# A change to a kernel

A Trainium2 kernel in raw Bass. Each change is traced through the code before it is run; then its result is given, and at the end why.

## The inputs

From the reference program:

~~~python
D_MODEL = 1024
BATCH = 1
SEQ = 256
DEPTH = 2
CHUNK = 64
BRANCH_W = 512
N_BRANCH = 3
EPS = 1e-6
SG_BLOCK = 128
SG_GROUPS = 4
SG_GROUP_W = BRANCH_W // SG_GROUPS
MLA_HEADS = 8
MLA_NOPE = 64
MLA_ROPE = 32
MLA_QK = MLA_NOPE + MLA_ROPE
MLA_V = 64
MLA_Q_RANK = 256
MLA_KV_RANK = 128
ROPE_THETA = 10000.0
Q_BLOCK = 128
GLA_HEADS = 4
GLA_DK = 64
GLA_DV = 128
GLA_GATE_RANK = 16
GLA_TAU = 16.0
SPLITS = (BRANCH_W, BRANCH_W, BRANCH_W,
          MLA_Q_RANK, MLA_KV_RANK, MLA_ROPE, MLA_HEADS * MLA_V,
          GLA_HEADS * GLA_DK, GLA_HEADS * GLA_DK, GLA_HEADS * GLA_DV,
          GLA_GATE_RANK, GLA_HEADS * GLA_DV,
          N_BRANCH * D_MODEL)
IN_COLS = sum(SPLITS)
DEPTH_2 = 1
HEAD_DIM = 64
GRID_W = 64
N_MEM = 256
NA_HEADS = 6
NA_WIN_ROWS = 8
NA_WIN_COLS = 16
ML_HEADS = 4
ML_CHUNK = 64
GDN_HEADS = 6
GDN_CHUNK = 64
CONV_K = 5
N_DIR = 2
XA_HEADS = 4
XA_HEAD_DIM = D_MODEL // XA_HEADS
D_FF = 4 * D_MODEL
NA_WIDTH = NA_HEADS * HEAD_DIM
def setup_inputs(seed=0):
    out = dict(first_inputs(seed))
    for name, value in second_inputs(seed + 1).items():
        if name != "x":
            out[name + "_2"] = value
    return out
def setup_inputs(seed=0):
    import zlib
    import numpy as np
    out = dict(_drawn_inputs(seed))
    spreads = {}
    factors = {'sg_ln_g': 8.0,
     'sg_ln_b': 8.0,
     'sg_b': 7.864,
     'mla_cq_g': 8.0,
     'mla_ckv_g': 8.0,
     'mla_q_g': 8.0,
     'mla_k_g': 8.0,
     'gla_o_g': 5.069,
     'norm_mix_w_2': 3.162,
     'na_rel_bias_2': 8.0,
     'ml_i_bias_2': 64.0,
     'ml_norm_w_2': 28.445,
     'gdn_norm_w_2': 8.0,
     'norm_xa_w_2': 8.0,
     'norm_mem_w_2': 8.0,
     'norm_ffn_w_2': 11.812,
     'norm_out_w_2': 8.13}
    for name, (base, spread) in spreads.items():
        noise = np.random.default_rng([zlib.crc32(name.encode()), seed]).standard_normal(out[name].shape)
        drawn = base * np.exp(spread * noise) if base else spread * noise
        out[name] = jnp.asarray(drawn.astype(out[name].dtype))
    for name, factor in factors.items():
        out[name] = (out[name] * factor).astype(out[name].dtype)
    return out
~~~

## The kernel

This version passes the check below. Parts that the changes do not touch are left out, as marked.

~~~python
from contextlib import ExitStack
import numpy as np
import concourse.bass as bass
from concourse import mybir
from concourse.alu_op_type import AluOpType as ALU
F32 = mybir.dt.float32
I32 = mybir.dt.int32
I8 = mybir.dt.int8
ACT = mybir.ActivationFunctionType
X = mybir.AxisListType.X
P = 128
S = 256
T = S // P
D = 1024
KD = D // P
BANK = 512
EPS = 1e-6
NEG = -1e30
DEPTH = 2
CH = 64
COL_U, COL_V, COL_Z = 0, 512, 1024
COL_CQ, COL_CKV, COL_KR, COL_ZB = 1536, 1792, 1920, 1952
COL_QC, COL_KC, COL_VC, COL_GC, COL_ZC, COL_GATE = 2464, 2720, 2976, 3488, 3504, 4016
MH, MQK, NOPE, ROPE = 8, 96, 64, 32
HALF = ROPE // 2
THETA = 10000.0
GH, GDK, GDV, GRANK, GTAU = 4, 64, 128, 16, 16.0
GELU_C = float(np.sqrt(2.0 / np.pi))
SLOTS1 = [(COL_CQ, 416, 1), (COL_ZB, 512, 1), (COL_U, 512, 1), (COL_V, 512, 1), (COL_Z, 512, 1),
          (COL_QC, 512, 1), (COL_GC, 528, 2), (COL_VC, 512, 1)]
NGATE = 6
BRANCHES = (1, 0, 2)
SC = [(0, 0, 8), (1, 0, 4), (1, 4, 4)]
TWO_PI = 2.0 * np.pi
PI_A = 6.28125
PI_B = float(np.float32(np.round((TWO_PI - PI_A) * 2.0 ** 22) / 2.0 ** 22))
PI_C = float(np.float32(TWO_PI - PI_A - PI_B))
ROUND = float(1.5 * 2 ** 23)
NH, HD, GW = 6, 64, 64
MLH = 4
GNH = 6
TAPS = 5
C_MLQ, C_MLK, C_MLV, C_MLO, C_MLI, C_MLF = 1152, 1408, 1664, 1920, 2176, 2184
C_GDQ, C_GDZ = 2192, 3344
SHIFT = C_GDZ - C_GDQ
K_GDZ, K_GDB, K_GDA = C_GDQ, C_GDQ + 384, C_GDQ + 396
SLOTS2 = [(C_GDQ, 512), (C_GDQ + 512, 512), (C_GDQ + 1024, 128)]
SLOTS2T = [(2048, 144, 2048), (C_GDZ, 408, K_GDZ), (0, 512, 0), (512, 512, 512), (1024, 512, 1024), (1536, 512, 1536)]
XH, XD = 4, 256
FF = 4096
SLOT_W = KD * 528
RING = 3
R_NORM, R_MIX, R_XA, R_MEM, R_FFN, R_CQ, R_CKV, R_SGB, R_CONV, R_END = 0, 16, 24, 32, 40, 48, 52, 54, 62, 107
def bc(ap, pos, n):
    dims = [list(d) for d in ap.ap]
    dims.insert(pos, [0, n])
    return bass.AP(tensor=ap.tensor, offset=ap.offset, ap=dims)
def build(nc, A, out):
    ctx = ExitStack()
    with ctx:
        def sb(name, shape, dt=F32):
            return ctx.enter_context(nc.sbuf_tensor(name, shape, dt))
        sems = {}
        made = {}
        def ev(name):
            if name not in sems:
                sems[name] = ctx.enter_context(nc.semaphore(name))
            return sems[name]
        def done(eng, ins, name):
            if isinstance(name, tuple):
                sem, value = name
            else:
                made[name] = made.get(name, 0) + 1
                sem, value = ev(name), made[name]
            ins.then_inc(sem, 1)
            eng.wait_ge(sem, value)
# ... lines 77 to 81 left out
        arena = sb("arena", [P, 23488])
        tiny = sb("tiny", [P, 544])
        ident = sb("ident", [P, P])
        blk = sb("blk", [P, P])
        causal = sb("causal", [P, 2, P])
        ones = sb("ones", [P, P])
        sel = sb("sel", [6, 6, P])
        cols = sb("cols", [P, R_END])
        rin = sb("rin", [P, 32])
# ... lines 91 to 93 left out
        posi = sb("posi", [P, T], I32)
        posf = sb("posf", [P, T])
        freq = sb("freq", [P, HALF])
        trig = sb("trig", [P, 2, T, HALF])
# ... lines 98 to 101 left out
        gdec = sb("gdec", [P, 4])
        level = sb("level", [P, 2, 6, P], I8)
        psum = ctx.enter_context(nc.psum_tensor("psum", [P, 8, BANK], F32))
        def at(where, off, *shape):
            n = int(np.prod(shape))
            ap = where[:, off:off + n]
            if len(shape) == 1:
                return ap
            names = "abcde"[:len(shape)]
            return ap.rearrange("p (%s) -> p %s" % (" ".join(names), " ".join(names)),
                                **dict(zip(names[1:], shape[1:])))
        proj = at(proj_all, 0, T, COL_GATE)
        gate = at(arena, 0, T, 3 * D)
        RA, RB, RC, PB = 6144, 9216, 13312, 17408
# ... lines 116 to 118 left out
        pT = at(arena, RB, 3, MH, P)
        tmp = at(arena, RC, 3072)
        mv = at(arena, RC + 3072, T, MH * NOPE)
        yT = at(arena, RB, 3, 4, S)
        sgw = at(arena, PB, 4, P)
# ... lines 124 to 132 left out
        bgate = at(arena, PB + 5440, 512)
        rows = at(arena, PB + 5952, P)
        N_LAYER_DMA = 11
        N_ROWS_DMA = 9
        N_SECOND_DMA = 30
        merged = at(arena, RA, T, D)
        cn = at(xn, 0, T, 384)
        cT = at(xn, 768, 3, S)
        glrT = at(xn, 0, S)
        gl_la = at(xn, 1024, T, 256)
        gl_b = at(xn, 1536, T, 256)
        gl_qk = at(arena, RA, T, 512)
        gl_ks = at(arena, RA + 1024, T, 256)
# ... lines 146 to 149 left out
        gl_att = at(arena, RB + 1024, T, 4, P)
        gl_o = at(arena, RC, T, 512)
        gl_sq = at(arena, RC + 1024, T, 512)
        proj2 = at(proj_all, 0, T, 2600)
        gd = at(proj_all, 5200, T, 1152)
# ... lines 155 to 159 left out
        PC = 22656
# ... lines 161 to 225 left out
        def open_bank(pe, name, n=1):
            if turn[0] % 8 + n > 8:
                turn[0] += 8 - turn[0] % 8
            b = turn[0] % 8
            turn[0] += n
            for lead, use in sorted({last[c] for c in range(b, b + n) if last[c]}):
                pe.wait_ge(bank_free[lead], use)
            uses[b] += 1
            for c in range(b, b + n):
                last[c] = (b, uses[b])
            assert name not in where, name
            where[name] = (b, uses[b])
            return bank_view(b, n)
        def bank_view(b, n):
            return psum[:, b, :] if n == 1 else psum[:, b:b + n, :].rearrange("p b n -> p (b n)")
        def filled(ins, name):
            ins.then_inc(bank_full[where[name][0]], 1)
        def full(eng, name, n=1):
            b, u = where[name]
            eng.wait_ge(bank_full[b], u)
            return bank_view(b, n)
        def copied(eng, *names):
            for b in sorted({where[n][0] for n in names}):
                eng.wait_ge(bank_free[b], max(where[n][1] for n in names if where[n][0] == b))
        def free(name):
            return bank_free[where[name][0]], where[name][1]
        slots = []
        release = []
        def slot_done(name):
            release.append((bank_full[where[name][0]], where[name][1]))
        def w_cols(w, c0, n):
            slots.append((w[:, c0:c0 + n].rearrange("(k p) n -> p k n", p=P), KD, n))
        def w_rows(w, r0):
            slots.append((w[r0:r0 + 4 * P, :].rearrange("(k p) n -> p k n", p=P), 4, D))
        for l in range(DEPTH):
# ... lines 261 to 286 left out
        def _(pe):
# ... lines 288 to 290 left out
            def take_slot():
                k = used[0]
                used[0] += 1
                pe.wait_ge(ev(f"ring_full{k % RING}"), 16 * (k // RING + 1))
                _, kd, n = slots[k]
                return ring[:, k % RING, 0:kd * n].rearrange("p (k n) -> p k n", n=n)
            def norm_T(i):
                for t in range(T):
                    pe.wait_ge(ev("xn_ready"), T * i + t + 1)
                    for h in range(2):
                        b = open_bank(pe, ("xT", i, t, h))
                        for k in range(4):
                            c = t * D + (4 * h + k) * P
                            m = turn_(b[:, k * P:(k + 1) * P], xn[:, c:c + P], ident[:, :])
                        filled(m, ("xT", i, t, h))
                copied(pe, *[("xT", i, t, h) for t in range(T) for h in range(2)])
            def gemm_cols(tag, lhs, parts=1, bias=None):
                w = take_slot()
                n = w.shape[2] // parts
# ... lines 310 to 335 left out
            def gemm_T(tag, rhs, pairs):
                w = take_slot()
                for g in range(pairs):
                    b = open_bank(pe, (*tag, g))
                    for f in range(2):
                        for k in range(KD):
                            c = (2 * g + f) * P
                            m = mm(b[:, f * S:(f + 1) * S], w[:, k, c:c + P], rhs[:, k, :], start=(k == 0), stop=(k == KD - 1))
                    filled(m, (*tag, g))
                slot_done((*tag, pairs - 1))
            def rows_T(tag, src):
                for t in range(T):
                    for h in range(2):
                        b = open_bank(pe, (*tag, t, h))
                        for k in range(4):
                            m = turn_(b[:, k * P:(k + 1) * P], src[:, t, (4 * h + k) * P:(4 * h + k + 1) * P], ident[:, :])
                        filled(m, (*tag, t, h))
                copied(pe, *[(*tag, t, h) for t in range(T) for h in range(2)])
            pe.wait_ge(ev("const_ready"), 1)
            pe.wait_ge(ev("rows_in"), 16 * N_ROWS_DMA)
            b = open_bank(pe, "cols")
            filled(turn_(b[:, 0:R_END], rows[0:R_END, :], ident[0:R_END, 0:R_END]), "cols")
            for l in range(DEPTH):
                def p1(i):
                    gemm_cols(("p1", l, i), hT, parts=SLOTS1[i][2])
                def gates(i):
                    gemm_cols(("gate", l, i), hT, bias=i)
# ... lines 363 to 403 left out
                    filled(m, ("sc", l, j))
                b = open_bank(pe, ("glrT", l))
                copied(pe, ("p1", l, 6, 0, 0), ("p1", l, 6, 1, 0))
                for t in range(T):
                    m = turn_(b[0:GRANK, t * P:(t + 1) * P], proj[:, t, COL_GC:COL_GC + GRANK], ident[:, :])
                filled(m, ("glrT", l))
                gates(0)
                copied(pe, ("glrT", l))
                b = open_bank(pe, ("gg", l))
                for t in range(T):
                    mm(b[:, t * 256:(t + 1) * 256], glrT[0:GRANK, t * P:(t + 1) * P], wgu[0:GRANK, :], start=True, stop=False)
                    m = mm(b[:, t * 256:(t + 1) * 256], ones[0:1, :], bgu[0:1, :], start=False, stop=True)
                filled(m, ("gg", l))
# ... lines 417 to 433 left out
                pe.wait_ge(ev("la_ready"), l + 1)
                for name, mat in (("gb", causal[:, 0, :]), ("gbl", blk[:, :])):
                    b = open_bank(pe, (name, l))
                    for t in range(T):
# ... lines 438 to 440 left out
                for n in range(1, 3):
                    r = CH * (n % 2)
                    for pr in range(2):
                        c = BANK * (n - 1) + pr
                        m = mm(b[:, c:c + 1], gl_la[r:r + CH, n // 2, pr * P:(pr + 1) * P], ones[r:r + CH, 0:1],
                               start=True, stop=True)
                filled(m, ("gdec", l))
# ... lines 448 to 525 left out
            def turns(name, pieces, rows_=P):
                b = open_bank(pe, name)
                for k, piece in enumerate(pieces):
                    m = turn_(b[0:rows_, k * P:(k + 1) * P], piece, ident[:, :])
                filled(m, name)
            def p2(i):
                gemm_cols(("p2", i), hT)
# ... lines 533 to 699 left out
            GROUPS = [(t, d, z) for t in range(T) for d in range(2) for z in range(2)]
# ... lines 701 to 704 left out
                def product(g):
                    t, d, z = g
                    copied(pe, ("inv0", *g) if k == 1 else ("ty", k - 1, *g))
                    b = open_bank(pe, ("tx", k, *g))
                    for r in range(3):
                        i = 3 * z + r
                        m = mm(b[:, r * P:(r + 1) * P], gd_a[:, t, d, i, :], gd_inv[0][:, t, d, i, :], start=True, stop=True)
                    filled(m, ("tx", k, *g))
# ... lines 713 to 835 left out
        def _(dve):
            V = nc.vector
            def v(ins, name="dve"):
                done(dve, ins, name)
            asked = [0]
            def rsqrt():
                asked[0] += 1
                dve.wait_ge(ev("rs_out"), asked[0])
            def normalise(i, src=None):
                src = x if src is None else src
                dve.wait_ge(ev("ssq_ready"), 2 * (i + 1))
                v(V.tensor_scalar(rin[:, 0:2], ssq[:, 0:2], 1.0 / D, EPS, ALU.mult, ALU.add), "rs_in")
                rsqrt()
                for t in range(T):
                    v(V.tensor_scalar(xn[:, t * D:(t + 1) * D], src[:, t, :], rout[:, t:t + 1], None, ALU.mult), "xn_ready")
            def add_x(tag):
                for t in range(T):
                    for h in range(2):
                        b = full(dve, (*tag, t, h))
                        dst = x[:, t, h * BANK:(h + 1) * BANK]
                        v(V.tensor_tensor(dst, dst, b, ALU.add), free((*tag, t, h)))
            def turned(i, r0, dst):
                for t in range(T):
                    for h in range(2):
                        n = ("xT", i, t, h)
                        b = full(dve, n).rearrange("p (k n) -> p k n", k=4)
                        v(V.tensor_tensor(dst[:, 4 * h:4 * h + 4, t * P:(t + 1) * P], b,
                                          bc(cols[:, r0 + 4 * h:r0 + 4 * h + 4], 2, P), ALU.mult), free(n))
            dve.wait_ge(ev("const_ready"), 1)
            dve.wait_ge(ev("pos_in"), 16)
            v(V.tensor_copy(posf[:, :], posi[:, :]))
            ang = at(tmp, 0, T, HALF)
            ang1 = tmp[:, 0:T * HALF]
            kk = tmp[:, 64:64 + T * HALF]
            for t in range(T):
                v(V.tensor_scalar(ang[:, t, :], freq[:, :], posf[:, t:t + 1], None, ALU.mult))
            v(V.tensor_scalar(kk, ang1, float(1.0 / TWO_PI), None, ALU.mult))
            v(V.tensor_scalar(kk, kk, ROUND, None, ALU.add))
            v(V.tensor_scalar(kk, kk, -ROUND, None, ALU.add))
            for part in (PI_A, PI_B, PI_C):
                v(V.scalar_tensor_tensor(out=ang1, in0=kk, scalar=-part, in1=ang1, op0=ALU.mult, op1=ALU.add))
            v(V.tensor_scalar(ang1, ang1, 3.1415925, -3.1415925, ALU.min, ALU.max))
            v(V.tensor_scalar(kk, ang1, -1.0, None, ALU.mult))
            v(V.tensor_tensor(kk, kk, ang1, ALU.max))
            v(V.tensor_scalar(kk, kk, -1.0, float(np.pi / 2), ALU.mult, ALU.add), "angle_ready")
            dve.wait_ge(ev("trig_ready"), 1)
            v(V.tensor_copy(cols[:, :], full(dve, "cols")[:, 0:R_END]), free("cols"))
            for l in range(DEPTH):
                normalise(l)
                turned(l, R_NORM + KD * l, hT)
                dve.wait_ge(ev("cssq_ready"), l + 1)
                v(V.tensor_scalar(rin[:, 0:2], ssq[:, 4:6], 1.0 / 256, EPS, ALU.mult, ALU.add))
                v(V.tensor_scalar(rin[:, 2:4], ssq[:, 6:8], 1.0 / 128, EPS, ALU.mult, ALU.add), "rs_in")
                rsqrt()
                for t in range(T):
                    v(V.tensor_scalar(cn[:, t, 0:256], proj[:, t, COL_CQ:COL_CQ + 256], rout[:, t:t + 1], None, ALU.mult))
                for t in range(T):
                    ins = V.tensor_scalar(cn[:, t, 256:384], proj[:, t, COL_CKV:COL_CKV + 128], rout[:, 2 + t:3 + t], None,
                                          ALU.mult)
                    v(ins, "cn_ready" if t else "dve")
                for t in range(T):
                    n = ("cT", l, t)
                    b = full(dve, n)
                    v(V.tensor_tensor(cT[:, 0:2, t * P:(t + 1) * P], b[:, 0:256].rearrange("p (k n) -> p k n", k=2),
                                      bc(cols[:, R_CQ + 2 * l:R_CQ + 2 * l + 2], 2, P), ALU.mult))
                    v(V.tensor_scalar(cT[:, 2, t * P:(t + 1) * P], b[:, 256:384], cols[:, R_CKV + l:R_CKV + l + 1], None,
                                      ALU.mult), free(n))
                for t in range(T):
# ... lines 904 to 907 left out
                qk2 = at(arena, RA, 2 * T * MH, MQK)
                v(V.tensor_reduce(ssq[:, 0:32], at(tmp, 0, 32, MQK), X, ALU.add))
                v(V.tensor_scalar(rin[:, :], ssq[:, 0:32], 1.0 / MQK, EPS, ALU.mult, ALU.add), "rs_in")
                rsqrt()
                v(V.tensor_tensor(qk2, qk2, bc(rout[:, :], 2, MQK), ALU.mult))
                for t in range(T):
                    for z in range(2):
                        dst = qk[:, t, z * MH:(z + 1) * MH, :]
                        v(V.tensor_tensor(dst, dst, bc(qk_g[:, z, :], 1, MH), ALU.mult))
                n = 2 * MH * HALF
                for t in range(T):
                    x1, x2 = qk[:, t, :, NOPE:NOPE + HALF], qk[:, t, :, NOPE + HALF:MQK]
                    cos, sin = bc(trig[:, 0, t, :], 1, 2 * MH), bc(trig[:, 1, t, :], 1, 2 * MH)
                    r = [at(tmp, k * n, 2 * MH, HALF) for k in range(4)]
                    v(V.tensor_tensor(r[0], x1, cos, ALU.mult))
                    v(V.tensor_tensor(r[1], x2, sin, ALU.mult))
# ... lines 924 to 927 left out
                uv = proj[:, :, 0:1024]
                th = at(tmp, 0, T, 1024)
                dve.wait_ge(ev("uvsq_ready"), l + 1)
                v(V.tensor_scalar(th, th, 0.044715, 1.0, ALU.mult, ALU.add))
# ... lines 932 to 934 left out
                zz = proj[:, :, COL_Z:COL_Z + 512]
                tz = at(tmp, 2048, T, 512)
                v(V.scalar_tensor_tensor(out=zz, in0=tz, scalar=1.0, in1=zz, op0=ALU.add, op1=ALU.mult), "tmp_free")
                for t in range(T):
                    v(V.bn_stats(stat[:, t, 0:6], proj[:, t, COL_V:COL_V + 512]))
                    v(V.bn_aggr(stat[:, t, 6:8], stat[:, t, 0:6]))
                v(V.tensor_scalar(rin[:, 0:2], stat[:, :, 7], 4 * EPS, None, ALU.add), "rs_in")
                rsqrt()
                for t in range(T):
# ... lines 944 to 950 left out
                for j, (t, h0, hn) in enumerate(SC):
                    n = P * (t + 1)
                    copied(dve, ("sc", l, j))
                    s3 = sc[:, j, :].rearrange("p (h n) -> p h n", n=n)
                    v(V.memset(s3[0:CH, :, n - CH:n], NEG))
                    v(V.tensor_reduce(smax[:, 0:hn], s3, X, ALU.max))
                    v(V.tensor_tensor(s3, s3, bc(smax[:, 0:hn], 2, n), ALU.subtract), "s_ready")
                for j, (t, h0, hn) in enumerate(SC):
# ... lines 959 to 965 left out
                b = full(dve, n).rearrange("p (t n) -> p t n", t=T)
                v(V.tensor_scalar(gl_la, b, 0.0, None, ALU.min), free(n))
                v(V.tensor_tensor(gl_la, gl_la, gl_b, ALU.subtract), "la_ready")
                for t in range(T):
                    n = ("pv", l, t)
                    b = full(dve, n).rearrange("p (h n) -> p h n", h=MH)
                    v(V.tensor_tensor(at(tmp, t * 512, MH, NOPE), b, bc(ssum[:, t * MH:(t + 1) * MH], 2, NOPE), ALU.mult), free(n))
                zb = proj[:, :, COL_ZB:COL_ZB + 512]
                zc = proj[:, :, COL_ZC:COL_ZC + 512]
                dve.wait_ge(ev("zb_ready"), l + 1)
                tb = at(tmp, 1024, T, 512)
                v(V.scalar_tensor_tensor(out=zb, in0=tb, scalar=1.0, in1=zb, op0=ALU.add, op1=ALU.mult))
                v(V.tensor_tensor(zb, zb, at(tmp, 0, T, 512), ALU.mult), "y0_ready")
                tc = at(tmp, 2048, T, 512)
                v(V.scalar_tensor_tensor(out=zc, in0=tc, scalar=1.0, in1=zc, op0=ALU.add, op1=ALU.mult))
                qc, kc = proj[:, :, COL_QC:COL_QC + 256], proj[:, :, COL_KC:COL_KC + 256]
                dve.wait_ge(ev("ge_ready"), l + 1)
                v(V.scalar_tensor_tensor(out=gl_qk[:, :, 0:256], in0=gl_e, scalar=GDK ** -0.5, in1=qc, op0=ALU.mult,
                                         op1=ALU.mult))
                v(V.tensor_tensor(gl_qk[:, :, 256:512], gl_e2, kc, ALU.mult))
                b = full(dve, ("gbl", l)).rearrange("p (t n) -> p t n", t=T)
                v(V.tensor_tensor(gl_b, b, gl_b, ALU.subtract), free(("gbl", l)))
# ... lines 988 to 999 left out
                for t in range(T):
                    n = ("gatt", l, t)
                    b = full(dve, n, 2)
                    for z in range(2):
                        ins = V.tensor_tensor(gl_att[:, t, 2 * z:2 * z + 2, :],
                                              b[:, z * BANK:z * BANK + 256].rearrange("p (h n) -> p h n", h=2),
                                              bc(causal[:, 0, :], 1, 2), ALU.mult)
                        v(ins, free(n) if z else "dve")
                n = ("sgT", l)
                b = full(dve, n).rearrange("p (g n) -> p g n", g=4)
                v(V.tensor_copy(sgwT[:, :, :], b))
                v(V.memset(sgwT[CH:P, :, 0:CH], 0.0), free(n))
                for t in range(T):
                    n = ("sv", l, t)
                    b = full(dve, n)
                    for g in range(4):
                        u = proj[:, t, g * P:(g + 1) * P]
                        c = R_SGB + 4 * l + g
                        last_one = (t, g) == (T - 1, 3)
                        v(V.scalar_tensor_tensor(out=u, in0=b[:, g * P:(g + 1) * P], scalar=cols[:, c:c + 1], in1=u,
# ... lines 1020 to 1029 left out
                v(V.tensor_scalar(rin[:, 0:8], ssq[:, 0:8], 1.0 / GDV, EPS, ALU.mult, ALU.add), "rs_in")
# ... lines 1031 to 1055 left out
                def tap(k):
                    c = R_CONV + 9 * k + j
                    return cols[:, c:c + 1]
# ... lines 1059 to 1204 left out
                v(V.tensor_scalar(rin[:, 0:T * heads], ssq[:, 0:T * heads], 1.0 / HD, EPS, ALU.mult, ALU.add), "rs_in")
# ... lines 1206 to 1222 left out
            v(V.tensor_scalar(rin[:, 0:24], ssq[:, 0:24], 4 * EPS, None, ALU.add), "rs_in")
# ... lines 1224 to 1273 left out
            GROUPS = [(t, d, z) for t in range(T) for d in range(2) for z in range(2)]
# ... lines 1275 to 1324 left out
            for t in range(T):
                for g in range(2):
                    n = ("xs", t, g)
                    b = full(dve, n).rearrange("p (h n) -> p h n", h=2)
                    v(V.tensor_reduce(smax[:, 0:2], b, X, ALU.max))
                    v(V.tensor_tensor(x_s[:, t, 2 * g:2 * g + 2, :], b, bc(smax[:, 0:2], 2, S), ALU.subtract), free(n))
            for t in range(T):
# ... lines 1332 to 1336 left out
            normalise(5)
            turned(5, R_FFN, hT)
            for i in range(16):
                copied(dve, ("f1", i // 2, i % 2))
# ... lines 1341 to 1349 left out
        def _(act):
            AC = nc.scalar.activation
            def a(ins, name="act"):
                done(act, ins, name)
            def quad(tag):
                return [(*tag, t, h) for t in range(T) for h in range(2)]
            def squares(src=None):
                src = x if src is None else src
                for t in range(T):
                    a(AC(tmp[:, 0:D], src[:, t, :], ACT.Square, accum_out=ssq[:, t:t + 1]), "ssq_ready")
            def copy_out(name, dst, n, shape=None, scale=1.0, func=ACT.Copy, rows_=P, banks=1):
                b = full(act, name, banks)[0:rows_, 0:n]
                if shape:
                    b = b.rearrange("p (a b) -> p a b", a=shape)
                a(AC(dst, b, func, scale=scale), free(name))
            act.wait_ge(ev("angle_ready"), 1)
            a(AC(trig[:, 1, :, :], at(arena, RC, T, HALF), ACT.Sin))
            a(AC(trig[:, 0, :, :], at(arena, RC + 64, T, HALF), ACT.Sin), "trig_ready")
            for l in range(DEPTH):
                def p1(i):
                    c0, n, parts = SLOTS1[i]
                    n //= parts
                    for t in range(T):
                        for q in range(parts):
                            copy_out(("p1", l, i, t, q), proj[:, t, c0 + q * n:c0 + (q + 1) * n], n)
                def gates(i):
                    for t in range(T):
                        copy_out(("gate", l, i, t, 0), gate[:, t, i * BANK:(i + 1) * BANK], BANK, scale=0.5, func=ACT.Tanh)
                if l == 0:
                    act.wait_ge(ev("x_in"), 16)
                else:
                    copied(act, *quad(("wo", l - 1)))
                squares()
                p1(0)
                for t in range(T):
                    a(AC(tmp[:, 0:256], proj[:, t, COL_CQ:COL_CQ + 256], ACT.Square, accum_out=ssq[:, 4 + t:5 + t]))
                for t in range(T):
                    a(AC(tmp[:, 0:128], proj[:, t, COL_CKV:COL_CKV + 128], ACT.Square, accum_out=ssq[:, 6 + t:7 + t]),
                      "cssq_ready" if t else "act")
                p1(1)
                p1(2)
                for t in range(T):
                    for h in range(2):
                        copy_out(("uq", l, t, h), qk[:, t, 4 * h:4 * h + 4, :], 384, shape=4)
                        n = ("ukv", l, t, h)
                        b = full(act, n).rearrange("p (h n) -> p h n", h=4)
# ... lines 1396 to 1398 left out
                act.wait_ge(ev("kr_ready"), l + 1)
                a(AC(at(arena, RC, 32, MQK), at(arena, RA, 32, MQK), ACT.Square), "qsq_ready")
                p1(3)
                p1(4)
                act.wait_ge(ev("qk_ready"), l + 1)
                a(AC(at(tmp, 0, T, 1024), proj[:, :, 0:1024], ACT.Square), "uvsq_ready")
                p1(5)
                act.wait_ge(ev("uvarg_ready"), l + 1)
                a(AC(tmp[:, 0:2048], tmp[:, 0:2048], ACT.Tanh, scale=GELU_C))
                a(AC(at(tmp, 2048, T, 512), proj[:, :, COL_Z:COL_Z + 512], ACT.Tanh, scale=0.5), "uvtanh_ready")
                for t in range(T):
                    for g in range(4):
# ... lines 1411 to 1451 left out
            def p2(i):
                _, n, c = SLOTS2T[i]
                for t in range(T):
                    copy_out(("p2", i, t, 0), proj2[:, t, c:c + n], n)
# ... lines 1456 to 1517 left out
            GROUPS = [(t, d, z) for t in range(T) for d in range(2) for z in range(2)]
# ... lines 1519 to 1567 left out
        def _(pool):
            G = nc.gpsimd
            def g(ins, name="pool"):
                done(pool, ins, name)
            def across(ap, n):
                return bass.AP(tensor=ap.tensor, offset=ap.offset, ap=[[0, P], [1, n]])
            def powers(n):
                for _ in range(n):
                    k = made.get("rs_out", 0)
                    pool.wait_ge(ev("rs_in"), k + 1)
                    g(G.tensor_tensor(rout[:, :], rin[:, :], mhalf[:, :], ALU.pow), "rs_out")
            pool.dma_start(posi[:, :], A["positions"].rearrange("a (t p) -> p (a t)", p=P),
                           allow_slow_non_contiguous=True).then_inc(ev("pos_in"), 16)
            for r0, src in ((R_NORM, A["norm_g"].rearrange("l (k p) -> (l k) p", p=P)),
                            (R_MIX, A["norm_mix_w_2"].rearrange("l (k p) -> (l k) p", p=P)),
                            (R_XA, A["norm_xa_w_2"].rearrange("l (k p) -> (l k) p", p=P)),
                            (R_MEM, A["norm_mem_w_2"].rearrange("l (k p) -> (l k) p", p=P)),
                            (R_FFN, A["norm_ffn_w_2"].rearrange("l (k p) -> (l k) p", p=P)),
                            (R_CQ, A["mla_cq_g"].rearrange("l (k p) -> (l k) p", p=P)),
                            (R_CKV, A["mla_ckv_g"]),
                            (R_SGB, A["sg_b"].rearrange("l g p -> (l g) p")),
                            (R_CONV, A["gdn_conv_w_2"][0].rearrange("k (j p) -> (k j) p", p=P))):
                pool.dma_start(rows[r0:r0 + src.shape[0], :], src).then_inc(ev("rows_in"), 16)
            g(G.memset(ones[:, :], 1.0))
            g(G.memset(ident[:, :], 0.0))
            g(G.affine_select(out=ident[:, :], in_=ident[:, :], compare_op=ALU.not_equal, fill=1.0, base=0,
                              pattern=[[-1, P]], channel_multiplier=1))
            g(G.memset(blk[:, :], 0.0))
            for r in (0, CH):
                g(G.memset(blk[r:r + CH, r:r + CH], 1.0))
            g(G.affine_select(out=causal[:, 0, :], in_=blk[:, :], compare_op=ALU.is_ge, fill=0.0, base=0,
                              pattern=[[1, P]], channel_multiplier=-1))
            g(G.affine_select(out=causal[:, 1, :], in_=blk[:, :], compare_op=ALU.is_ge, fill=0.0, base=0,
                              pattern=[[-1, P]], channel_multiplier=1))
            g(G.memset(sel[:, :, :], 0.0))
            g(G.affine_select(out=sel[:, :, :], in_=sel[:, :, :], compare_op=ALU.not_equal, fill=1.0, base=0,
                              pattern=[[-1, 6], [0, P]], channel_multiplier=1))
            g(G.memset(level[:, :, :, :], 0))
            for k in range(6):
                w = 2 ** k
                for side in range(2):
                    m = level[:, side, k, :].rearrange("p (b w) -> p b w", w=2 * w)
                    m = m[:, :, w:2 * w] if side == 0 else m[:, :, 0:w]
                    g(G.memset(m, 1))
                    low = side * w
                    g(G.affine_select(out=m, in_=m, compare_op=ALU.is_ge, fill=0.0, base=-low, pattern=[[-2 * w, P // (2 * w)], [0, w]],
                                      channel_multiplier=1))
                    g(G.affine_select(out=m, in_=m, compare_op=ALU.is_ge, fill=0.0, base=low + w - 1,
                                      pattern=[[2 * w, P // (2 * w)], [0, w]], channel_multiplier=-1))
            g(G.memset(mhalf[:, :], -0.5))
            g(G.memset(rin[:, :], 1.0))
            for i in range(HALF):
                f = np.float32(1.0) / np.power(np.float32(THETA), np.float32(i) * np.float32(2.0) / np.float32(ROPE))
                g(G.memset(freq[:, i:i + 1], float(np.float32(f))), "const_ready" if i == HALF - 1 else "pool")
            for l in range(DEPTH):
                if l:
                    copied(pool, *[("wo", l - 1, t, h) for t in range(T) for h in range(2)])
                for dst, src in ((sgw, A["sg_w"][l].rearrange("g i j -> i g j")),
                                 (ln_g, across(A["sg_ln_g"][l], 512)),
                                 (ln_b, across(A["sg_ln_b"][l], 512)),
                                 (wuq, A["mla_w_uq"][l].rearrange("(k p) n -> p k n", p=P)),
                                 (wukv, A["mla_w_ukv"][l]),
                                 (qk_g[:, 0, :], across(A["mla_q_g"][l], MQK)),
                                 (qk_g[:, 1, :], across(A["mla_k_g"][l], MQK)),
                                 (o_g, across(A["gla_o_g"][l], GDV)),
                                 (wgu[0:GRANK, :], A["gla_w_gate"][l]),
                                 (bgu[0:1, :], A["gla_b_gate"][l:l + 1, :]),
                                 (bgate[0:6, :], A["b_gate"][l].rearrange("(a n) -> a n", n=BANK))):
                    pool.dma_start(dst, src).then_inc(ev("layer_in"), 16)
                powers(5)
            copied(pool, *[("wo", DEPTH - 1, t, h) for t in range(T) for h in range(2)])
            bias = A["na_rel_bias_2"]
            rows_n, cols_n = bias.shape[2], bias.shape[3]
            for t in range(T):
                for rl in range(2):
                    for h in range(NH):
                        off = h * rows_n * cols_n + (7 - 2 * t - rl) * cols_n + 15 - 63
                        src = bass.AP(tensor=bias.tensor, offset=bias.offset + off, ap=[[1, 64], [cols_n, 4], [1, GW]])
                        dst = na_raw[64 * rl:64 * rl + 64, t, h, :].rearrange("p (a b) -> p a b", a=4)
                        pool.dma_start(dst, src).then_inc(ev("second_in"), 16)
            for dst, src in ((ml_w, across(A["ml_norm_w_2"][0], 256)), (gd_w, across(A["gdn_norm_w_2"][0], 384)),
                             (if_b[:, 0:8], across(A["ml_i_bias_2"][0], 8)), (if_b[:, 8:16], across(A["ml_f_bias_2"][0], 8)),
                             (dt_b, across(A["gdn_dt_bias_2"][0], 12)), (a_log, across(A["gdn_a_log_2"][0], 12))):
                pool.dma_start(dst, src).then_inc(ev("second_in"), 16)
            g(G.memset(mirror, 0.0))
            for r in range(2):
                m64 = mirror[:, 64 * r:64 * r + 64]
                g(G.affine_select(out=m64, in_=m64, compare_op=ALU.not_equal, fill=1.0, base=-63 - 64 * r,
                                  pattern=[[1, 64]], channel_multiplier=1))
            g(G.memset(na_mask, 0.0))
            for r in range(2):
                lo, hi = na_mask[64 * r:64 * r + 64, 0:48], na_mask[64 * r:64 * r + 64, 16:64]
                g(G.affine_select(out=lo, in_=lo, compare_op=ALU.is_ge, fill=NEG, base=8, pattern=[[1, 48]], channel_multiplier=-1))
                g(G.affine_select(out=hi, in_=hi, compare_op=ALU.is_ge, fill=NEG, base=7 - 16, pattern=[[-1, 48]],
                                  channel_multiplier=1))
            for d in range(2):
                g(G.tensor_tensor(nstrict[:, d, :], ident[:, :], causal[:, d, :], ALU.subtract))
            g(G.memset(first[:, :, :], 0.0))
            for r in range(2):
                g(G.memset(first[64 * r:64 * r + 1, r, :], 1.0), "second_const" if r else "pool")
            powers(4)
            pool.wait_ge(ev("mixed_ready"), 1)
            pool.dma_start(mem[:, :, :], A["mem_2"][0].rearrange("(t p) d -> p t d", p=P)).then_inc(ev("tail_in"), 16)
            pool.dma_start(out_g, across(A["norm_out_w_2"], D)).then_inc(ev("tail_in"), 16)
            powers(4)
        @block.sync
        def _(sp_):
            sp_.dma_start(x[:, :, :], A["x"][0].rearrange("(t p) d -> p t d", p=P)).then_inc(ev("x_in"), 16)
            for k, (src, kd, n) in enumerate(slots):
                if k >= RING:
                    sem, value = release[k - RING]
                    sp_.wait_ge(sem, value)
                dst = ring[:, k % RING, 0:kd * n].rearrange("p (k n) -> p k n", n=n)
                sp_.dma_start(dst, src).then_inc(ev(f"ring_full{k % RING}"), 16)
            for t in range(T):
                sp_.wait_ge(ev("out_ready"), t + 1)
                sp_.dma_start(out[0, t * P:(t + 1) * P, :], xn[:, t * D:(t + 1) * D]).then_inc(ev("stored"), 16)
            sp_.wait_ge(ev("stored"), 16 * T)
_INS = ['x', 'positions', 'norm_g', 'w_in', 'b_gate', 'sg_ln_g', 'sg_ln_b', 'sg_w', 'sg_b', 'mla_cq_g', 'mla_ckv_g',
        'mla_w_uq', 'mla_w_ukv', 'mla_q_g', 'mla_k_g', 'gla_w_gate', 'gla_b_gate', 'gla_o_g', 'w_branch', 'w_out',
        'mem_2', 'norm_mix_w_2', 'w_in_2', 'na_rel_bias_2', 'ml_i_bias_2', 'ml_f_bias_2', 'ml_norm_w_2',
        'gdn_conv_w_2', 'gdn_a_log_2', 'gdn_dt_bias_2', 'gdn_norm_w_2', 'w_out_2', 'norm_xa_w_2', 'norm_mem_w_2',
        'w_xq_2', 'w_xkv_2', 'w_xo_2', 'norm_ffn_w_2', 'w_ff1_2', 'w_ff2_2', 'norm_out_w_2']
def kernel(**inputs):
    import numpy as _np
# ... lines 1693 to 1697 left out
    for name in _INS:
        a = _np.ascontiguousarray(inputs[name])
        arrays[f"in_{name}"] = a
        args[name] = nc.dram_tensor(f"in_{name}", a.shape, _mybir.dt.from_np(a.dtype), kind="ExternalInput").ap()
    out = nc.dram_tensor("out_0", (1, S, D), F32, kind="ExternalOutput").ap()
# ... lines 1703 to 1706 left out
~~~

## The check

Each version is built for the chip and then run in the instruction-level simulator with its race detector on. The run must end, and the outputs must be finite and agree with the reference within bounds. A version can fail by a data race, a semaphore race, a deadlock, NaN or inf, wrong values, a read of memory that it has not written, or a refusal by the build. The simulator fills memory that was never written with NaN and refuses most reads of bytes that still belong to an earlier tile. The race detector takes semaphore waits and drains, with what follows from them, as order. Queue order serves between TensorE's matmuls and transposes, except in the row-tile case below; on another engine it does not order a compute instruction's write after an earlier compute instruction's read, whatever the distance. It also counts as data races, when nothing orders them, two engines on one PSUM bank and 32-partition quadrant, reads included; two matmuls from different row tiles of one tiling mode into one bank and quadrant; and two Pool instructions in which different Q7 cores both read or both write the same 16 partitions, the cores being counted from each operand's start partition. A wait on an engine's compute instruction covers its earlier compute instructions. Most reads of SBUF or PSUM bytes last written under another tensor's name are refused, padding included.

## Change 1, to the kernel above

~~~diff
--- before.py
+++ after.py
@@ -136,6 +136,7 @@
         N_ROWS_DMA = 9
         N_SECOND_DMA = 30
         merged = at(arena, RA, T, D)
+        ang, ang1, ang2 = at(arena, 0, T, HALF), at(arena, 0, T * HALF), at(arena, 64, T * HALF)
         cn = at(xn, 0, T, 384)
         cT = at(xn, 768, 3, S)
         glrT = at(xn, 0, S)
@@ -407,6 +408,7 @@
                 for t in range(T):
                     m = turn_(b[0:GRANK, t * P:(t + 1) * P], proj[:, t, COL_GC:COL_GC + GRANK], ident[:, :])
                 filled(m, ("glrT", l))
+                pe.wait_ge(ev("const_ready"), 2)
                 gates(0)
                 copied(pe, ("glrT", l))
                 b = open_bank(pe, ("gg", l))
@@ -861,28 +863,28 @@
                         b = full(dve, n).rearrange("p (k n) -> p k n", k=4)
                         v(V.tensor_tensor(dst[:, 4 * h:4 * h + 4, t * P:(t + 1) * P], b,
                                           bc(cols[:, r0 + 4 * h:r0 + 4 * h + 4], 2, P), ALU.mult), free(n))
-            dve.wait_ge(ev("const_ready"), 1)
-            dve.wait_ge(ev("pos_in"), 16)
-            v(V.tensor_copy(posf[:, :], posi[:, :]))
-            ang = at(tmp, 0, T, HALF)
-            ang1 = tmp[:, 0:T * HALF]
-            kk = tmp[:, 64:64 + T * HALF]
-            for t in range(T):
-                v(V.tensor_scalar(ang[:, t, :], freq[:, :], posf[:, t:t + 1], None, ALU.mult))
-            v(V.tensor_scalar(kk, ang1, float(1.0 / TWO_PI), None, ALU.mult))
-            v(V.tensor_scalar(kk, kk, ROUND, None, ALU.add))
-            v(V.tensor_scalar(kk, kk, -ROUND, None, ALU.add))
-            for part in (PI_A, PI_B, PI_C):
-                v(V.scalar_tensor_tensor(out=ang1, in0=kk, scalar=-part, in1=ang1, op0=ALU.mult, op1=ALU.add))
-            v(V.tensor_scalar(ang1, ang1, 3.1415925, -3.1415925, ALU.min, ALU.max))
-            v(V.tensor_scalar(kk, ang1, -1.0, None, ALU.mult))
-            v(V.tensor_tensor(kk, kk, ang1, ALU.max))
-            v(V.tensor_scalar(kk, kk, -1.0, float(np.pi / 2), ALU.mult, ALU.add), "angle_ready")
-            dve.wait_ge(ev("trig_ready"), 1)
-            v(V.tensor_copy(cols[:, :], full(dve, "cols")[:, 0:R_END]), free("cols"))
+            def rotary_tables():
+                dve.wait_ge(ev("pos_in"), 16)
+                v(V.tensor_copy(posf[:, :], posi[:, :]))
+                for t in range(T):
+                    v(V.tensor_scalar(ang[:, t, :], freq[:, :], posf[:, t:t + 1], None, ALU.mult))
+                v(V.tensor_scalar(ang2, ang1, float(1.0 / TWO_PI), None, ALU.mult))
+                v(V.tensor_scalar(ang2, ang2, ROUND, None, ALU.add))
+                v(V.tensor_scalar(ang2, ang2, -ROUND, None, ALU.add))
+                for part in (PI_A, PI_B, PI_C):
+                    v(V.scalar_tensor_tensor(out=ang1, in0=ang2, scalar=-part, in1=ang1, op0=ALU.mult, op1=ALU.add))
+                v(V.tensor_scalar(ang1, ang1, 3.1415925, -3.1415925, ALU.min, ALU.max))
+                v(V.tensor_scalar(ang2, ang1, -1.0, None, ALU.mult))
+                v(V.tensor_tensor(ang2, ang2, ang1, ALU.max))
+                v(V.tensor_scalar(ang2, ang2, -1.0, float(np.pi / 2), ALU.mult, ALU.add), "angle_ready")
             for l in range(DEPTH):
                 normalise(l)
+                if l == 0:
+                    v(V.tensor_copy(cols[:, :], full(dve, "cols")[:, 0:R_END]), free("cols"))
                 turned(l, R_NORM + KD * l, hT)
+                if l == 0:
+                    dve.wait_ge(ev("const_ready"), 1)
+                    rotary_tables()
                 dve.wait_ge(ev("cssq_ready"), l + 1)
                 v(V.tensor_scalar(rin[:, 0:2], ssq[:, 4:6], 1.0 / 256, EPS, ALU.mult, ALU.add))
                 v(V.tensor_scalar(rin[:, 2:4], ssq[:, 6:8], 1.0 / 128, EPS, ALU.mult, ALU.add), "rs_in")
@@ -914,6 +916,8 @@
                     for z in range(2):
                         dst = qk[:, t, z * MH:(z + 1) * MH, :]
                         v(V.tensor_tensor(dst, dst, bc(qk_g[:, z, :], 1, MH), ALU.mult))
+                if l == 0:
+                    dve.wait_ge(ev("trig_ready"), 1)
                 n = 2 * MH * HALF
                 for t in range(T):
                     x1, x2 = qk[:, t, :, NOPE:NOPE + HALF], qk[:, t, :, NOPE + HALF:MQK]
@@ -978,6 +982,8 @@
                 v(V.tensor_tensor(zb, zb, at(tmp, 0, T, 512), ALU.mult), "y0_ready")
                 tc = at(tmp, 2048, T, 512)
                 v(V.scalar_tensor_tensor(out=zc, in0=tc, scalar=1.0, in1=zc, op0=ALU.add, op1=ALU.mult))
+                if l == 0:
+                    dve.wait_ge(ev("const_ready"), 2)
                 qc, kc = proj[:, :, COL_QC:COL_QC + 256], proj[:, :, COL_KC:COL_KC + 256]
                 dve.wait_ge(ev("ge_ready"), l + 1)
                 v(V.scalar_tensor_tensor(out=gl_qk[:, :, 0:256], in0=gl_e, scalar=GDK ** -0.5, in1=qc, op0=ALU.mult,
@@ -1362,9 +1368,6 @@
                 if shape:
                     b = b.rearrange("p (a b) -> p a b", a=shape)
                 a(AC(dst, b, func, scale=scale), free(name))
-            act.wait_ge(ev("angle_ready"), 1)
-            a(AC(trig[:, 1, :, :], at(arena, RC, T, HALF), ACT.Sin))
-            a(AC(trig[:, 0, :, :], at(arena, RC + 64, T, HALF), ACT.Sin), "trig_ready")
             for l in range(DEPTH):
                 def p1(i):
                     c0, n, parts = SLOTS1[i]
@@ -1376,7 +1379,7 @@
                     for t in range(T):
                         copy_out(("gate", l, i, t, 0), gate[:, t, i * BANK:(i + 1) * BANK], BANK, scale=0.5, func=ACT.Tanh)
                 if l == 0:
-                    act.wait_ge(ev("x_in"), 16)
+                    act.wait_ge(ev("x_in"), 16 * T)
                 else:
                     copied(act, *quad(("wo", l - 1)))
                 squares()
@@ -1386,6 +1389,10 @@
                 for t in range(T):
                     a(AC(tmp[:, 0:128], proj[:, t, COL_CKV:COL_CKV + 128], ACT.Square, accum_out=ssq[:, 6 + t:7 + t]),
                       "cssq_ready" if t else "act")
+                if l == 0:
+                    act.wait_ge(ev("angle_ready"), 1)
+                    a(AC(trig[:, 1, :, :], ang, ACT.Sin))
+                    a(AC(trig[:, 0, :, :], at(arena, 64, T, HALF), ACT.Sin), "trig_ready")
                 p1(1)
                 p1(2)
                 for t in range(T):
@@ -1578,48 +1585,41 @@
                     g(G.tensor_tensor(rout[:, :], rin[:, :], mhalf[:, :], ALU.pow), "rs_out")
             pool.dma_start(posi[:, :], A["positions"].rearrange("a (t p) -> p (a t)", p=P),
                            allow_slow_non_contiguous=True).then_inc(ev("pos_in"), 16)
-            for r0, src in ((R_NORM, A["norm_g"].rearrange("l (k p) -> (l k) p", p=P)),
-                            (R_MIX, A["norm_mix_w_2"].rearrange("l (k p) -> (l k) p", p=P)),
-                            (R_XA, A["norm_xa_w_2"].rearrange("l (k p) -> (l k) p", p=P)),
-                            (R_MEM, A["norm_mem_w_2"].rearrange("l (k p) -> (l k) p", p=P)),
-                            (R_FFN, A["norm_ffn_w_2"].rearrange("l (k p) -> (l k) p", p=P)),
-                            (R_CQ, A["mla_cq_g"].rearrange("l (k p) -> (l k) p", p=P)),
-                            (R_CKV, A["mla_ckv_g"]),
-                            (R_SGB, A["sg_b"].rearrange("l g p -> (l g) p")),
-                            (R_CONV, A["gdn_conv_w_2"][0].rearrange("k (j p) -> (k j) p", p=P))):
-                pool.dma_start(rows[r0:r0 + src.shape[0], :], src).then_inc(ev("rows_in"), 16)
             g(G.memset(ones[:, :], 1.0))
             g(G.memset(ident[:, :], 0.0))
             g(G.affine_select(out=ident[:, :], in_=ident[:, :], compare_op=ALU.not_equal, fill=1.0, base=0,
                               pattern=[[-1, P]], channel_multiplier=1))
-            g(G.memset(blk[:, :], 0.0))
-            for r in (0, CH):
-                g(G.memset(blk[r:r + CH, r:r + CH], 1.0))
-            g(G.affine_select(out=causal[:, 0, :], in_=blk[:, :], compare_op=ALU.is_ge, fill=0.0, base=0,
-                              pattern=[[1, P]], channel_multiplier=-1))
-            g(G.affine_select(out=causal[:, 1, :], in_=blk[:, :], compare_op=ALU.is_ge, fill=0.0, base=0,
-                              pattern=[[-1, P]], channel_multiplier=1))
-            g(G.memset(sel[:, :, :], 0.0))
-            g(G.affine_select(out=sel[:, :, :], in_=sel[:, :, :], compare_op=ALU.not_equal, fill=1.0, base=0,
-                              pattern=[[-1, 6], [0, P]], channel_multiplier=1))
-            g(G.memset(level[:, :, :, :], 0))
-            for k in range(6):
-                w = 2 ** k
-                for side in range(2):
-                    m = level[:, side, k, :].rearrange("p (b w) -> p b w", w=2 * w)
-                    m = m[:, :, w:2 * w] if side == 0 else m[:, :, 0:w]
-                    g(G.memset(m, 1))
-                    low = side * w
-                    g(G.affine_select(out=m, in_=m, compare_op=ALU.is_ge, fill=0.0, base=-low, pattern=[[-2 * w, P // (2 * w)], [0, w]],
-                                      channel_multiplier=1))
-                    g(G.affine_select(out=m, in_=m, compare_op=ALU.is_ge, fill=0.0, base=low + w - 1,
-                                      pattern=[[2 * w, P // (2 * w)], [0, w]], channel_multiplier=-1))
             g(G.memset(mhalf[:, :], -0.5))
             g(G.memset(rin[:, :], 1.0))
             for i in range(HALF):
                 f = np.float32(1.0) / np.power(np.float32(THETA), np.float32(i) * np.float32(2.0) / np.float32(ROPE))
                 g(G.memset(freq[:, i:i + 1], float(np.float32(f))), "const_ready" if i == HALF - 1 else "pool")
+            def masks():
+                g(G.memset(blk[:, :], 0.0))
+                for r in (0, CH):
+                    g(G.memset(blk[r:r + CH, r:r + CH], 1.0))
+                g(G.affine_select(out=causal[:, 0, :], in_=blk[:, :], compare_op=ALU.is_ge, fill=0.0, base=0,
+                                  pattern=[[1, P]], channel_multiplier=-1))
+                g(G.affine_select(out=causal[:, 1, :], in_=blk[:, :], compare_op=ALU.is_ge, fill=0.0, base=0,
+                                  pattern=[[-1, P]], channel_multiplier=1))
+                g(G.memset(sel[:, :, :], 0.0))
+                g(G.affine_select(out=sel[:, :, :], in_=sel[:, :, :], compare_op=ALU.not_equal, fill=1.0, base=0,
+                                  pattern=[[-1, 6], [0, P]], channel_multiplier=1))
+                g(G.memset(level[:, :, :, :], 0))
+                for k in range(6):
+                    w = 2 ** k
+                    for side in range(2):
+                        m = level[:, side, k, :].rearrange("p (b w) -> p b w", w=2 * w)
+                        m = m[:, :, w:2 * w] if side == 0 else m[:, :, 0:w]
+                        g(G.memset(m, 1))
+                        low = side * w
+                        g(G.affine_select(out=m, in_=m, compare_op=ALU.is_ge, fill=0.0, base=-low, pattern=[[-2 * w, P // (2 * w)], [0, w]],
+                                          channel_multiplier=1))
+                        g(G.affine_select(out=m, in_=m, compare_op=ALU.is_ge, fill=0.0, base=low + w - 1,
+                                          pattern=[[2 * w, P // (2 * w)], [0, w]], channel_multiplier=-1),
+                          "const_ready" if (k, side) == (5, 1) else "pool")
             for l in range(DEPTH):
+                powers(1)
                 if l:
                     copied(pool, *[("wo", l - 1, t, h) for t in range(T) for h in range(2)])
                 for dst, src in ((sgw, A["sg_w"][l].rearrange("g i j -> i g j")),
@@ -1634,7 +1634,11 @@
                                  (bgu[0:1, :], A["gla_b_gate"][l:l + 1, :]),
                                  (bgate[0:6, :], A["b_gate"][l].rearrange("(a n) -> a n", n=BANK))):
                     pool.dma_start(dst, src).then_inc(ev("layer_in"), 16)
-                powers(5)
+                powers(1)
+                if l == 0:
+                    masks()
+                powers(3)
+            powers(1)
             copied(pool, *[("wo", DEPTH - 1, t, h) for t in range(T) for h in range(2)])
             bias = A["na_rel_bias_2"]
             rows_n, cols_n = bias.shape[2], bias.shape[3]
@@ -1665,14 +1669,25 @@
             g(G.memset(first[:, :, :], 0.0))
             for r in range(2):
                 g(G.memset(first[64 * r:64 * r + 1, r, :], 1.0), "second_const" if r else "pool")
-            powers(4)
+            powers(3)
             pool.wait_ge(ev("mixed_ready"), 1)
             pool.dma_start(mem[:, :, :], A["mem_2"][0].rearrange("(t p) d -> p t d", p=P)).then_inc(ev("tail_in"), 16)
             pool.dma_start(out_g, across(A["norm_out_w_2"], D)).then_inc(ev("tail_in"), 16)
             powers(4)
         @block.sync
         def _(sp_):
-            sp_.dma_start(x[:, :, :], A["x"][0].rearrange("(t p) d -> p t d", p=P)).then_inc(ev("x_in"), 16)
+            for t in range(T):
+                sp_.dma_start(x[:, t, :], A["x"][0, t * P:(t + 1) * P, :]).then_inc(ev("x_in"), 16)
+            for r0, src in ((R_NORM, A["norm_g"].rearrange("l (k p) -> (l k) p", p=P)),
+                            (R_MIX, A["norm_mix_w_2"].rearrange("l (k p) -> (l k) p", p=P)),
+                            (R_XA, A["norm_xa_w_2"].rearrange("l (k p) -> (l k) p", p=P)),
+                            (R_MEM, A["norm_mem_w_2"].rearrange("l (k p) -> (l k) p", p=P)),
+                            (R_FFN, A["norm_ffn_w_2"].rearrange("l (k p) -> (l k) p", p=P)),
+                            (R_CQ, A["mla_cq_g"].rearrange("l (k p) -> (l k) p", p=P)),
+                            (R_CKV, A["mla_ckv_g"]),
+                            (R_SGB, A["sg_b"].rearrange("l g p -> (l g) p")),
+                            (R_CONV, A["gdn_conv_w_2"][0].rearrange("k (j p) -> (k j) p", p=P))):
+                sp_.dma_start(rows[r0:r0 + src.shape[0], :], src).then_inc(ev("rows_in"), 16)
             for k, (src, kd, n) in enumerate(slots):
                 if k >= RING:
                     sem, value = release[k - RING]
~~~

### Trace

1. The diff, hunk by hunk.
   - `ang, ang1, ang2` become shared names over arena columns 0:32 and 64:96, inside `gate` (0:6144). They used to lie in `tmp` at RC.
   - PE gains `pe.wait_ge(ev("const_ready"), 2)` before `gates(0)`.
   - DVE loses its opening waits, its rotary block and its `cols` copy. After the change, `normalise(0)` comes first, then the `cols` copy, `turned`, a `const_ready` 1 wait and `rotary_tables()`.
   - DVE gains a `trig_ready` wait before the rope products and a `const_ready` 2 wait before the GLA products.
   - ACT loses its opening `angle_ready` wait and the two Sin activations. They move after `cssq_ready`. Its `x_in` threshold becomes `16 * T`.
   - Pool loses the nine `rows` loads. Its mask building moves into `masks()`, and `powers` is split as 1, 1, 3 per layer, then 1, 3, 4.
   - Sync loads `x` in two DMAs, then issues the nine `rows` loads.

2. Sync loads. Is `x` complete when ACT reads it? The two DMAs add 16 each to `x_in`, and ACT waits for 32. The Trainium skill's DMA page warns that two DMAs sharing a semaphore make an intermediate value meaningless. Here the threshold is the full total, so both have landed. The `rows` loads add 9 × 16 = 144, and PE waits for `16 * N_ROWS_DMA` = 144. The source and destination shapes are those of the old loads, and the plain copies are legal from the sync queue. This closes.

3. `const_ready` counts. Pool's `done` raises it to 1 on the last `freq` memset (i = 15) and to 2 on the last level select, (k, side) = (5, 1). Only those two instructions carry the name. PE's first wait, at 1, covers `ones` and `ident`, and `ident` is all that the `cols` transpose and the `xT` transposes need. The printed PE uses of `causal` and `blk`, in `("gb", ...)` and `("gbl", ...)`, come after the new wait at 2. DVE's printed use of `causal`, in the `gatt` product, follows its own wait at 2. This closes for the printed lines.

4. Could the wait at 2 deadlock? `masks()` needs `powers` requests 1 and 2. Request 1 is `normalise(0)`, which needs only ACT's squares. Request 2 comes after `cssq_ready`, which ACT raises after `p1(0)`, and PE's `gemm_cols` for slot 0 precedes `gates(0)`. DVE runs `rotary_tables()` before it waits for `cssq_ready`, with `pos_in` coming from Pool's first DMA, so `angle_ready` never waits on ACT's later work. ACT waits for `angle_ready` only after raising `cssq_ready`. Request 3, the qk statistics, is served after `masks()`, which itself waits for nothing. No cycle appears.

5. `powers` totals. Before: 5 + 5 + 4 + 4 = 18. After: per layer 1 + 1 + 3 = 5, twice, then 1 + 3 + 4 = 8, again 18. In layer 1 the first request comes before the `copied(... "wo", 0 ...)` wait on Pool. ACT itself waits for those same copies before `squares()`, so the request still arrives. After the loop, `powers(1)` takes the next request before the second-half loads. The DVE lines between are partly left out.

6. The new scratch at arena 0:32 and 64:96. Who else touches it? `gate` is written by ACT's `gates(i)`, which follow ACT's own Sin reads, and `done` makes ACT wait on each activation. DVE's writes come before `angle_ready`, which ACT has waited for. `ang` covers T × HALF = 32 columns, and `ang2` at 64 does not overlap it. `freq` is read after `const_ready` 1. `trig` is read by DVE after `trig_ready` 1. The Sin inputs are SBUF float32. This closes.

7. The `cols` copy. PE fills the bank after `const_ready` 1 and `rows_in`, before the `xT` work. DVE copies after `full(dve, "cols")`, and `turned` reads `cols` after that, with `v` waiting. This closes.

8. What did the removed `dve.wait_ge(ev("const_ready"), 1)` guard besides `freq`? Pool runs `g(G.memset(rin[:, :], 1.0))` before the `freq` memsets. In the old code every DVE write of `rin` came after that wait, so the memset was ordered first.

9. After the change DVE's first instruction is in `normalise(0)`: `dve.wait_ge(ev("ssq_ready"), 2 * (i + 1))`, i.e. 2, then `V.tensor_scalar(rin[:, 0:2], ssq[:, 0:2], 1.0 / D, EPS, ...)`. Does the wait carry any Pool progress? `ssq_ready` is raised by ACT's two Square activations. Before them ACT waits only for `x_in` 32, which the sync DMAs raise, and those DMAs wait for nothing. ACT's former `angle_ready` wait, which went through DVE back to `const_ready`, is also gone.

10. Does another path join the two? PE's `const_ready` wait reaches DVE only through `full(dve, "cols")`, after the `rin` write. The relocated `const_ready` 1 wait comes after `turned`. `rsqrt()` waits on `rs_out`, whose Pool instruction does follow the memset, but that wait also stands after the write. In the other direction, Pool's `rs_in` wait is in `powers`, later than the memset. So Pool's write of `rin[:, 0:32]` and DVE's write of `rin[:, 0:2]` have no order either way.

11. Is the overlap real? Both write columns 0:2 on all 128 partitions. If the memset lands last, the mean squares become 1.0 and the norm is wrong. The load and the squares probably take longer than Pool's few memsets, so values may well come out right. A timing margin, however, is not a wait, and the check counts semaphore waits and drains as order.

12. Other operands of that stretch: `mhalf` is written and read on Pool, each instruction waited for. ACT's later `ssq` columns 4:8 are disjoint from 0:2. DVE's write of `xn` comes after `rsqrt()`. Nothing else is unordered there.

13. Weighing. The only fault met is the write-after-write on `rin` at the very first DVE instruction. It is unordered on every schedule and precedes every other new access. Wrong values would need an unlikely late memset. The forecast is a data race between Pool's `memset(rin)` and `normalise(0)`'s write.

Verdict before the run: it fails with a data race (chance of passing: 5 in 100).

### Result

The version failed with a data race.

~~~text
RaceCondition: Single-core race (core 0)
WRITE(rin) without proper synchronization with prior op WRITE(rin) which is Pool instruction #11, but this WRITE is only synchronized with Pool instructions through #4.
Prior Instruction I-6769 :  PL Memset wait:S[pool]>=4 out=[dt.float32@rin_set:[[32, 128], [1, 32]]] mode=Const constant=1065353216  update:S[pool]++1
Current Instruction I-3986 : DVE TensorScalarPtr wait:S[ssq_ready]>=2 out=[dt.float32@rin_set:[[32, 128], [1, 2]]] in=[dt.float32@ssq_set:[[32, 128], [1, 2]], 0.0009765625, 0.000001] op0=AluOpType.mult reverse0=False op1=AluOpType.add reverse1=False apply_transpose=False is_tensor_scalar_addr=False is_scalar_tensor_tensor=False is_tensor_tensor_scan=False negate_second_output=False  update:S[rs_in]++1
~~~

## Trying a fix

Steps 8 to 11 of the trace found this fault. The message's Pool instruction #11 is `g(G.memset(rin[:, :], 1.0))`, and its DVE instruction, waiting only for `ssq_ready` 2, is the first write in `normalise(0)`. Pool is known only through #4. One `const_ready` wait ahead of that write supplies the order.

~~~diff
--- before.py
+++ after.py
@@ -878,4 +878,5 @@
                 v(V.tensor_tensor(ang2, ang2, ang1, ALU.max))
                 v(V.tensor_scalar(ang2, ang2, -1.0, float(np.pi / 2), ALU.mult, ALU.add), "angle_ready")
+            dve.wait_ge(ev("const_ready"), 1)
             for l in range(DEPTH):
                 normalise(l)
@@ -884,5 +885,4 @@
                 turned(l, R_NORM + KD * l, hT)
                 if l == 0:
-                    dve.wait_ge(ev("const_ready"), 1)
                     rotary_tables()
                 dve.wait_ge(ev("cssq_ready"), l + 1)
~~~

Pool raises `const_ready` to 1 on the last `freq` memset, after the `rin` memset, so the wait orders both before every DVE instruction and still covers `rotary_tables()`. Pool needs nothing from DVE before that increment, so no deadlock arises, and no count changes. The increment to 2 is ordered after the one counted. What remains is a second fault in left-out lines, such as an early reader of `causal` or `blk`; that seems unlikely. Chance of passing: 88 in 100.

The patched version passed the check.

The run confirms that the `const_ready` wait ahead of `normalise(0)` cures the race and that no second fault shows in the simulator; the patched version was not run on a chip. It gives up one overlap: only the first `tensor_scalar` can no longer run ahead of Pool's `freq` memsets, since the `pow` behind `rsqrt()` follows them anyway. A separate count on the `rin` memset, waited for at the same place, would keep even that overlap.

## Why change 1 failed

The rule that decides the case is the check's own: only semaphore waits and drains, with what follows from them, order two engines. In the passing kernel `dve.wait_ge(ev("const_ready"), 1)` opened DVE's stream, so every DVE write of `rin` came after Pool's memset. The Trainium skill's architecture page likewise calls unsynchronised access a real hazard.

On a chip a memset landing between DVE's write and Pool's `pow` would put 1.0 in both norm columns; such a late memset is unlikely, and not run.

The trace in hindsight. The forecast was right, and steps 8 to 10 decided it. Two side remarks are false. Step 10: the `const_ready` wait "reaches DVE only through `full(dve, "cols")`"; the `xT` waits in `turned` carry it too, equally after the `rin` write. Step 13: the write "precedes every other new access"; the two new `x` loads must finish before it, as `ssq_ready` depends on `x_in` 32. Recounted and correct: 144 for `rows_in`, 18 `powers` on both sides, 32 columns for `ang`. Steps 3 to 6 rested partly on left-out lines; the patched version, which keeps the other new waits, the arena scratch and the `powers` split, settles those doubts in the simulator.

To carry over. When an engine's opening wait is moved later, list every buffer that the signalling engine, or an engine it had waited for directly or through others, read or wrote before that signal. Check that no instruction now ahead of the wait overwrites any of them, reads one that those engines wrote, or, reads included, uses a PSUM bank and 32-partition quadrant that another engine among them used, unless another wait or a drain orders it; `normalise(0)` overwrote `rin` here with no such order.
